# A change to a kernel

A Trainium2 kernel in raw Bass. Each change is traced through the code before it is run; then its result is given, and at the end why.

## The inputs

From the reference program:

~~~python
D_MODEL = 2048
BATCH = 1
SEQ = 256
DEPTH = 1
MIX_WIDTH = D_MODEL
RWKV_WIDTH = MIX_WIDTH // 2
RWKV_HEAD = 64
RWKV_HEADS = RWKV_WIDTH // RWKV_HEAD
DECAY_LORA = 64
AAA_LORA = 64
GATE_LORA = 160
RWKV_LN_EPS = 64e-5
ATT_WIDTH = MIX_WIDTH - RWKV_WIDTH
ATT_HEAD = 128
ATT_HEADS = ATT_WIDTH // ATT_HEAD
ATT_KV_HEADS = 2
IDX_HEADS = 16
IDX_HEAD = 64
TOPK_MAX = 256
Q_BLOCK = 128
ROPE_THETA = 500000.0
N_MEM = 256
CROSS_HEADS = 4
CROSS_HEAD = 128
D_FF = 4 * D_MODEL
NORM_EPS = 1e-5
RWKV_SPLITS = (RWKV_WIDTH, RWKV_WIDTH, RWKV_WIDTH, DECAY_LORA, AAA_LORA, GATE_LORA)
ATT_SPLITS = (ATT_WIDTH, ATT_KV_HEADS * ATT_HEAD, ATT_KV_HEADS * ATT_HEAD,
              IDX_HEADS * IDX_HEAD, IDX_HEAD, IDX_HEADS)
RWKV_COLS = sum(RWKV_SPLITS)
ATT_COLS = sum(ATT_SPLITS)
IN_COLS = RWKV_COLS + ATT_COLS
GRID_W = 64
CTX_LEN = 256
N_MIXERS = 3
N_MOD = 6
EPS = 1e-6
NEG_INF = -1e30
D_FF_2 = 5632
FFN_CONV = 3
CHUNK = 128
A_WIDTH = 2 * D_MODEL
A_GROUPS = 16
NA_HEADS = 16
def setup_inputs(seed=0):
    out = dict(first_inputs(seed))
    for name, value in second_inputs(seed + 1).items():
        if name != "x":
            out[name + "_2"] = value
    return out
def setup_inputs(seed=0):
    import zlib
    import numpy as np
    out = dict(_drawn_inputs(seed))
    spreads = {}
    factors = {'a0': 3.11,
     'k_k': 3.615,
     'lnx_w': 5.928,
     'lnx_b': 6.297,
     'norm_cross': 8.0,
     'norm_mem': 8.0,
     'norm_mlp': 7.546,
     'ffn_conv_b_2': 5.219}
    for name, (base, spread) in spreads.items():
        noise = np.random.default_rng([zlib.crc32(name.encode()), seed]).standard_normal(out[name].shape)
        drawn = base * np.exp(spread * noise) if base else spread * noise
        out[name] = jnp.asarray(drawn.astype(out[name].dtype))
    for name, factor in factors.items():
        out[name] = (out[name] * factor).astype(out[name].dtype)
    return out
~~~

## The kernel

This version passes the check below. Parts that the changes do not touch are left out, as marked.

~~~python
from contextlib import ExitStack
import numpy as np
import concourse.bass as bass
from concourse import mybir
F32 = mybir.dt.float32
F32R = mybir.dt.float32r
I32 = mybir.dt.int32
U8 = mybir.dt.uint8
ALU = mybir.AluOpType
ACT = mybir.ActivationFunctionType
AX_X = mybir.AxisListType.X
P = 128
T = 256
D = 2048
DC = D // P
# ... lines 16 to 23 left out
EPS_1 = 1e-5
# ... lines 25 to 28 left out
IDX_SCALE = 16 ** -0.5 * 64 ** -0.5
# ... lines 30 to 32 left out
COL = {}
# ... lines 34 to 39 left out
    COL[_name] = _n
    _n += _w
NPAR = _n
NT = 47
T_LORA, T_QI, T_Q, T_KA, T_VA, T_K, T_R, T_V = 0, 3, 11, 19, 21, 23, 31, 39
T_KI, R_KI, R_WI = 2, 32, 96
MU_OF = {T_R: 0, T_K: 8, T_V: 16, T_LORA: 24}
MIXED = [0, 1, 2] + list(range(T_K, NT))
C_HALF = float(np.exp(-0.5))
TW = T + 1
C_ID, C_ONES, C_BLK1, C_BLK64, C_ROPE, C_ROPEI, C_DUP, C_DUPR = range(8)
class Steps:
    def __init__(self, sems, names, later=None):
        self.sems, self.names, self.next = sems, names.split(), [0] * len(sems)
        self.later = later.split() if later else self.names
        assert sorted(self.names) == sorted(self.later)
    def order(self, i):
        return self.later if i else self.names
    def wait(self, eng, g, i, name):
        eng.wait_ge(self.sems[g], len(self.names) * i + self.order(i).index(name) + 1)
    def done(self, ins, g, name):
        i, k = divmod(self.next[g], len(self.names))
        assert self.order(i)[k] == name, (self.order(i)[k], name)
        self.next[g] += 1
        ins.then_inc(self.sems[g], 1)
def make_mixers(nc, at, sem, A, K, e):
    proj, par, col, one, ps, ident, act_in = (e[x] for x in "proj par col one ps ident act_in".split())
# ... lines 67 to 84 left out
    W = 9 * K
    OP = OR + 36 * K
# ... lines 87 to 89 left out
    tb = temps("tb", [P, 2, T], OT0, 6 * K, OP, W)
# ... lines 91 to 118 left out
    OW = e["O_ACT"] + 16 * K
    tab = at("tab", [P, 4, T], OW)
# ... lines 121 to 124 left out
    ki2 = at("ki2", [P, T], OA)
# ... lines 126 to 128 left out
    bias = at("bias", [P, 384], e["O_HL"] + 8 * K)
    wi = at("wi", [P, 2, 16], e["O_HL"] + 9 * K + 512)
# ... lines 131 to 145 left out
    YT = steps("tail_t", "mu va vb")
    lw_in, lw2_in, mk_in, pos_in = sem("lw_in"), sem("lw2_in"), sem("mk_in"), sem("pos_in")
    swapped, kd_in, rt_zero = [sem(f"swapped{g}") for g in range(4)], sem("kd_in"), sem("rt_zero")
    SWAPPED = {}
    for g, names in enumerate((("r2", "q0", "q2", "k0"), ("r3", "q1", "q3"), ("r0",), ("r1",))):
        n = 0
        for name in names:
            n += 64 if name[0] == "r" else 32
# ... lines 154 to 161 stand in the diff
    JD = Steps([sem("sel_d")], "cp " + " ".join(f"m{r}{b} r{r}{b}" for r in range(8) for b in range(2)) + " eq bi")
    JP = Steps([sem("sel_p")], "c0 c1 d0 d1")
    softmax = lambda k: f"sm{k} ma{k} mb{k} ng{k} "
    HD = Steps([sem("att_d")], "".join(softmax(k) for k in range(4)) + "rc0 rc1 rc2 rc3 " + "".join(
        (softmax(k + 4) if k < 4 else "") + (f"rc{k + 3} " if 1 <= k < 5 else "") + f"lo{k} " for k in range(8)))
    HA = Steps([sem("att_a")], "".join(f"ea{k} eb{k} " for k in range(4)) + "pc0 pc1 h0 " + "".join(
        (f"ea{k + 2} eb{k + 2} " if k < 6 else "") + (f"pc{k} " if k < 8 else "") + f"h{k - 1} " for k in range(2, 9)))
    HT = Steps([sem("att_t")], "s0 s1 s2 s3 s4 s5 s6 s7 pt0 " + "".join((f"pt{k + 1} " if k < 7 else "") + f"o{k} " for k in range(8)))
    HP = Steps([sem("att_p")], " ".join(f"na{k} nb{k}" for k in range(8)))
    RWKV_ALL = len(YD.names) * 4
    def sync(sp):
        for g in lanes:
            sp.wait_ge(YD.sems[g], RWKV_ALL)
    def loads(act):
        act.dma_start(blk[:, :, :], A["const"][:, C_BLK1:C_BLK1 + 2, :]).then_inc(mk_in, 16)
        act.dma_start(mk[:, :, :], A["masks"]).then_inc(mk_in, 16)
    def late_loads(act):
        act.dma_start(lwa0[:, :, :, :], A["lora"][0:2].rearrange("n p b c -> p n b c")).then_inc(lw_in, 16)
    def lora_act(act):
        act.wait_ge(e["sh_done"], 3)
        act.activation(proj[0:64, T_LORA, 1:TW], proj[0:64, T_LORA, 1:TW], ACT.Tanh).then_inc(pre_a, 1)
        act.activation(proj[:, T_LORA + 1, 1:TW], proj[:, T_LORA + 1, 1:TW], ACT.Sigmoid).then_inc(pre_a, 1)
        act.activation(proj[0:32, T_LORA + 2, 1:TW], proj[0:32, T_LORA + 2, 1:TW], ACT.Sigmoid).then_inc(pre_a, 1)
    tiles = lambda n: (proj[:, T_R + n, 1:TW], proj[:, T_K + n, 1:TW], proj[:, T_V + n, 1:TW])
    chunks = lambda x: x.rearrange("p (c t) -> p c t", t=CH)
    swap = lambda x: x.rearrange("p (b c t) -> p c b t", b=2, c=2)
    by_head = lambda x: x.rearrange("p (b h f) -> p h b f", b=2, h=2)
    def swap_rows(eng, name, tile):
        g, half, starts = SWAPPED[name][0], 8 if name[0] == "r" else 16, (0, CH) if name[0] == "r" else (0,)
        for a in starts:
# ... lines 192 to 198 stand in the diff
            sp.dma_start(kd[a:a + CH, 0, :], proj[R_KI:R_KI + CH, T_KI, 1:TW]).then_inc(kd_in, 16)
            for to, fr in ((0, 8), (8, 0)):
                sp.dma_start(kd[a + to:a + to + 8, 1, :], proj[R_KI + fr:R_KI + fr + 8, T_KI, 1:TW]).then_inc(kd_in, 16)
        stream(16, 28)
# ... lines 203 to 209 stand in the diff
            k[0] += 1
            pool.wait_ge(tab_p, k[0])
        two_pi = 2 * np.pi
# ... lines 213 to 216 left out
        for x in (rt[0], rt[1], kd):
            pool.memset(x[:, :, :], 0.0).then_inc(rt_zero, 1)
        pool.dma_start(posi[:, :], A["pos"].to_broadcast([P, T])).then_inc(pos_in, 16)
# ... lines 220 to 225 stand in the diff
        def swap_halves(name, tile, last):
            ID.wait(pool, 0, 0, last)
            swap_rows(pool, name, tile)
        for q in (2, 3, 0, 1):
            link(pool.tensor_scalar(ang, tp[:, 2, :], col("inv_freq", q // 2), None, ALU.mult))
# ... lines 231 to 267 left out
    def bank(i, g, what):
        return ps[:, BANKS[i > 0][what](g), :]
    def spread_bank(i, g):
# ... lines 271 to 422 left out
    def index_scalar(act, n):
# ... lines 424 to 437 left out
        if n == 70:
            ID.wait(act, 0, 0, "k0q")
            act.wait_ge(e["sh_done"], MIXED.index(T_K + 1) + 1)
# ... lines 441 to 449 left out
        if n == 88:
            decays_a(act, 0)
        if n == 96:
# ... lines 453 to 460 stand in the diff
    def index_vector(dve, n):
        def d(name, ins, chain=False):
            ID.done(ins, 0, name)
            if chain:
                ID.wait(dve, 0, 0, name)
        def rope(name, tile, cosine):
            x = proj[:, tile:tile + 2, 1:TW]
            g, landed = SWAPPED[name]
            table = lambda q: tab[:, q:q + 1, :].to_broadcast([P, 2, T])
            dve.wait_ge(swapped[g], landed)
# ... lines 471 to 476 stand in the diff
                for b in range(2):
                    s = slice(0, P) if b == 0 else slice(P, 384)
                    d(f"a{j}{hd}{b}", dve.scalar_tensor_tensor(sc[:, s], rel[j % 2][:, hd, s], wi[:, b, 2 * j + hd:2 * j + hd + 1],
# ... lines 480 to 485 stand in the diff
        if n == 32:
            dve.wait_ge(kd_in, 96)
            d("ki1", dve.tensor_tensor(kd[:, 0, :], kd[:, 0, :], tab[:, 2, :], ALU.mult))
            d("ki2", dve.tensor_tensor(kd[:, 1, :], kd[:, 1, :], tab[:, 3, :], ALU.mult), True)
# ... lines 490 to 501 stand in the diff
                for j in js:
                    add_scores(j)
        if n == 62:
# ... lines 505 to 507 left out
        if n == 72:
            dve.wait_ge(mk_in, 32)
            dve.tensor_scalar(omka, col("k_a", 0, RWT), -1.0, 1.0, ALU.mult, ALU.add).then_inc(pre_d, 1)
# ... lines 511 to 529 left out
    def select(dve, n):
        def jd(name, ins, chain=False):
# ... lines 532 to 545 left out
        if n == 18:
            JD.wait(dve, 0, 0, "r71")
            jd("eq", dve.tensor_scalar(bias[:, :], wk[:, :], -3e38, None, ALU.is_equal), True)
            jd("bi", dve.tensor_scalar(bias[:, :], bias[:, :], 1e30, -1e30, ALU.mult, ALU.add))
    def index_tensor(pe, g, s):
        def scores(j):
            o = score_bank(j)
            for b in range(2):
                for hd in range(2):
                    q = slice(CH * hd, CH * hd + CH)
                    ins = pe.matmul(ps[:, o + hd, b * P:b * P + P * (b + 1)], proj[q, T_QI + j, 1 + b * P:1 + (b + 1) * P],
# ... lines 557 to 563 stand in the diff
                ins = pe.transpose(ps[:, 3, b * P:(b + 1) * P], proj[:, T_KI, 1 + b * P:1 + (b + 1) * P], ident[:, :])
            IT.done(ins, 0, "wt")
        if (g, s) == (4, 0):
            ID.wait(pe, 0, 0, "wi")
        if (g, s) == (4, 3):
            evacuated(4)
            ID.wait(pe, 0, 0, "ki3")
            scores(0)
        if (g, s) == (4, 5):
            ID.wait(pe, 0, 0, "r1q")
            scores(1)
            IA.wait(pe, 0, 0, "rl0")
            scores(2)
        if (g, s) == (5, 0):
            IA.wait(pe, 0, 0, "rl2")
# ... lines 579 to 626 left out
    def pd(dve, i, g, name, ins, chain=False):
# ... lines 628 to 685 left out
        def cd(i, g, name, ins, chain=False):
# ... lines 687 to 733 left out
        def yd_(i, g, name, ins, chain=False):
# ... lines 735 to 767 left out
        def hd_(name, ins, chain=False):
# ... lines 769 to 869 left out
    def spread(pe, out, x):
        for b in range(2):
            for hd in range(2):
                ins = pe.matmul(out[rows(hd), b * P:(b + 1) * P], x[:, 2 * b + hd:2 * b + hd + 1].to_broadcast([P, CH]), ident[:, :],
                         start=True, stop=True)
        return ins
# ... lines 876 to 1122 left out
    return dict(sync=sync, early_swaps=early_swaps, gpsimd=gpsimd, scalar=scalar, vector=vector, tensor=tensor, loads=loads,
                late_loads=late_loads, lora_act=lora_act, index_scalar=index_scalar,
                index_vector=index_vector, index_tensor=index_tensor, lo=HD.sems[0], lo_all=len(HD.names))
def schedule(loop, iters, lens, split, evac, primed=0, ahead=None, aside=None, tail_first=False, early=None, first=None, firsts=3):
    S, R = sum(lens), RING + 1
    due, end = {}, 0
# ... lines 1129 to 1169 left out
def mu_of(j):
    return max((t, j - t + MU_OF[t]) for t in MU_OF if t <= j)[1]
# ... lines 1172 to 1182 left out
        self.n0, self.g0, self.lens, self.iters, self.S = n0, g0, lens, iters, sum(lens)
# ... lines 1184 to 1189 left out
    def tile(self, i, g, t):
        return 4 * self.group(i, g) + t
    def bank(self, g, t):
        return 4 * ((self.g0 + g) % 2) + t
def build(nc, A, out):
    ctx = ExitStack()
    def sem(name):
        return ctx.enter_context(nc.semaphore(name))
    def sems(names):
        return [sem(x) for x in names.split()]
# ... lines 1200 to 1202 left out
    K = 1024
    def at(name, shape, off, dt=F32, end=None):
        size = 4
        for d in shape[1:]:
            size *= d
        assert off + size <= (room if end is None else end), (name, off, size)
        return nc.alloc_sbuf_tensor_at(name, shape, dt, offset=base + off)
    O_RAW, O_HI, O_LO, O_XN, O_ACT, O_P = 16 * K, 32 * K, 48 * K, 64 * K, 96 * K, 128 * K
    O_KV = O_P + (48 * TW * 4 + 31) // 32 * 32
    O_ADA = O_KV + 8 * K
    O_PAR = O_ADA + 8 * K
    O_TMP = O_PAR + (NPAR * 4 + 31) // 32 * 32
# ... lines 1215 to 1218 left out
    xn = at("xn", [P, DC, 2 * T], O_XN, F32R)
    act_in = at("act_in", [P, DC, 2 * T], O_ACT, F32R)
    proj = at("proj", [P, NT, TW], O_P)
    kv = at("kv", [P, 8, T], O_KV)
    adaw = at("adaw", [P, 2, SLOT], O_ADA)
    par = at("par", [P, NPAR], O_PAR)
    hl = at("hl", [P, 4, T], O_TMP)
    tt = at("tt", [P, 4, T], O_TMP + 4 * K)
    ss = at("ss", [P, T], O_TMP + 8 * K)
    rstd = at("rstd", [P, T], O_TMP + 9 * K)
    ident = at("ident", [P, P], O_TMP + 10 * K)
    ones = at("ones", [P, P], O_TMP + 10 * K + 512)
    mod = at("mod", [P, 96 + 2 * DC], O_TMP + 11 * K)
    zero = at("zero", [P, 1], O_TMP + 11 * K + 576)
    memx = at("memx", [P, DC, T], O_KV)
    sqm = at("sqm", [P, 4, T], O_P)
# ... lines 1235 to 1252 left out
    nt = at("nt", [P, 8, 2], O_TMP + 11 * K + 864)
# ... lines 1254 to 1266 left out
    ps = ctx.enter_context(nc.psum_tensor("ps", [P, 8, 512], F32))
    def col(name, j=0, n=1):
        c = COL[name] + j
        return par[:, bass.ds(c, n)] if not isinstance(c, int) else par[:, c:c + n]
    def one(x):
        return x.rearrange("p a c -> p (a c)")
    L, n, g = {}, 0, 0
# ... lines 1274 to 1276 left out
        L[name] = Lin(n, g, lens, it)
# ... lines 1278 to 1283 left out
    FED = ("w_in", "mlp", "a_v", "ffn")
    primed = lambda nm: 2 * RING if nm in FED else RING if nm in AHEAD.values() else int(nm == "mix_out")
    LATE = ("v", "o", "mlp", "a_uo")
# ... lines 1287 to 1294 stand in the diff
    ada_sum, mod_done, c_in, c_done, r_kept = sems("ada_sum mod_done c_in c_done r_kept")
    par_in, const_in, mem_in, mix_in, out_in = sems("par_in const_in mem_in mix_in out_in")
    sq_done, ss_done, stat_done, rt_done, rs_done, rstd_done = sems(
        "sq_done ss_done stat_done rt_done rs_done rstd_done")
    rs2_done, spread_done, xp_done, xh_done, xn_ready = sems("rs2_done spread_done xp_done xh_done xn_ready")
    h_sum, r_done, ah_done, ai_ready, g_done, v_done = sems("h_sum r_done ah_done ai_ready g_done v_done")
    cols_zero, h_normed, fin_done = sems("cols_zero h_normed fin_done")
    nf_in, fg_in, hn_done, sqt_done, scaled_a, scaled_d, turned = sems("nf_in fg_in hn_done sqt_done scaled_a scaled_d turned")
    conv_turned, conv_done, gate_in, based = sems("conv_turned conv_done gate_in based")
    x_t, x_a, x_d = sems("x_t x_a x_d")
    mb_done, sh_done, omu_done = sems("mb_done sh_done omu_done")
    m_t, m_a, m_d = sems("m_t m_a m_d")
    y_done, y_sum, s_done, pads = sems("y_done y_sum s_done pads")
    NORM = {nm: k for k, nm in enumerate(["mix", "mem", "cross", "mlp", "final", "g0", "g1", "out"])}
    SQ, k = {}, 0
    for nm, c in [("mix", 16), ("mem", 16), ("cross", 16), ("mlp", 16)]:
        SQ[nm] = (k, k + c)
# ... lines 1312 to 1327 left out
        return ps[:, L[NEXT[nm]].bank(1, j % 4), 0:T]
    def token_wait(eng, lin, i, g, b):
        if b == 0:
# ... lines 1331 to 1342 stand in the diff
    AI = {"mlp": 0, "a_uo": 64, "ffn": 96, "ffn_tail": 128}
    loaded = []
    def preload(act, func):
        k = len(loaded)
        loaded.append(func)
        act.activation(scr[:, k % 16:k % 16 + 1], zero[:, :], func)
# ... lines 1349 to 1355 stand in the diff
    norm_after = {"mlp": L["mlp"].g0}
    FT = {"ffn": 0, "ffn_tail": 64}
    FC = {"ffn": 0, "ffn_tail": 32}
# ... lines 1359 to 1370 left out
    def cross_exponentials(act):
        for k in range(4):
            XD.wait(act, 0, 0, f"ng{k}")
            for b in range(2):
                XA.done(act.activation(sx[:, k, b, :], score_of(k)[:, b, :], ACT.Exp, bias=stx[:, k, b:b + 1],
                                       scale=nt[:, 7, b:b + 1], accum_out=stx[:, k, 2 + b:3 + b]), 0, f"e{k}{b}")
# ... lines 1377 to 1425 left out
    def cross_values(pe):
        evacuated = lambda b: pe.wait_ge(evac_done, 8 + L["v"].tile(0, 0, 2 * b) + 2)
        def part(k, m):
            return pe.matmul(ps[:, out_bank(k), 0:T], vx[:, k, m, :],
                             pxt[:, k, 2 * m:2 * m + 2, :].rearrange("p a b -> p (a b)"), start=m == 0, stop=m == 1)
# ... lines 1431 to 1439 left out
    v_summed, v_root, v_scaled, w_scaled, mixed, shaped = sems("v_summed v_root v_scaled w_scaled mixed shaped")
# ... lines 1441 to 1481 left out
    def mixing(pe, g, s):
# ... lines 1483 to 1490 left out
        for gr in range(4 * k, 4 * k + 4):
            for q in range(2):
                for c in range(2):
                    ins = pe.matmul(ps[:, mix_bank(k) + gr % 4, (2 * q + c) * P:(2 * q + c + 1) * P],
                                    vtk[:, gr, c, q * P:(q + 1) * P], wsr[c][:, gr, :], start=True, stop=True)
            ins.then_inc(mixed, 1)
# ... lines 1497 to 1506 stand in the diff
              .then_inc(w_landed[r], 16)
        def load_ada(m, r):
            sp.wait_ge(ada_sum, m + 1)
            sp.dma_start(ada_land[r], A["ada"][bass.ds(m, 1), :, :].rearrange("a p c -> (a p) c"))\
              .then_inc(ada_landed[r], 16)
        def stream(n0, n1):
            with sp.Fori(0, (n1 - n0) // 4) as q:
# ... lines 1514 to 1524 stand in the diff
        for r in range(RING):
            load(first + r, r)
        sp.wait_ge(mixer["lo"], mixer["lo_all"])
        def stream_with_ada(n0, m0, count):
            with sp.Fori(0, (count - 4) // 4) as q:
# ... lines 1530 to 1536 left out
        mlp, a_v, uo = L["mlp"], L["a_v"], L["a_uo"]
# ... lines 1538 to 1542 left out
        sp.wait_ge(mixed, 16)
        stream_with_ada(uo.n0 + 64, ADA_MLP + ADA_V, ADA_V)
        stream(L["ffn"].n0, NSLOT)
        for k, (b, c, n, e) in enumerate(OUT):
            sp.wait_ge(scaled_d if e == 0 else scaled_a, 10 + sum(x[3] == e for x in OUT[:k]) + 1)
            sp.dma_start(out[b, :, c:c + n], fin[:, b, c:c + n]).then_inc(out_in, 16)
        sp.wait_ge(out_in, 16 * len(OUT))
    @block.gpsimd
    def _(pool):
        pool.memset(proj[:, :, 0:1], 0.0).then_inc(cols_zero, 1)
        pool.memset(zero[:, :], 0.0).then_inc(cols_zero, 1)
        pool.memset(ones[:, :], 1.0).then_inc(cols_zero, 1)
        def sum_squares(nm):
            n0 = SQ[nm][0]
            if NORM[nm] > 0 and nm != "mem":
# ... lines 1558 to 1565 stand in the diff
                    pool.wait_ge(ss_done, m)
                acc, new, first = (ssm, sqm[:, q % 4, :], q == 0) if nm == "mem" else (ss, tt[:, q % 4, :], q == 0)
                if first:
# ... lines 1569 to 1575 stand in the diff
        def gains_out(k, at):
            pool.wait_ge(ada_sum, 4 + 2 * (at + DC))
            pool.dma_start(gates[k:k + 1, :].rearrange("a (m p) -> p (a m)", p=P), mod[:, at:at + DC],
                           allow_slow_non_contiguous=True).then_inc(gate_in, 16)
        def gains_in(k):
            pool.wait_ge(gate_in, k * GATE_IN + 16)
            pool.dma_start(gate_row[:, :, :].rearrange("p a f -> p (a f)"), gates[k:k + 1, :].to_broadcast([P, D])).then_inc(gate_in, 16)
# ... lines 1583 to 1590 left out
    def _(act):
        loop = looped(act)
        def split(lin):
            def f(i, p):
                r = p % RING
                act.wait_ge(w_landed[r], 16 * (lin.n0 // 4 + i * (lin.S // 4) + p // 4 + 1))
                act.wait_ge(slot_used, lin.slot(i, p) + 1)
                act.activation(whi[:, r, :], raw[:, r, :], ACT.Copy).then_inc(hi_done, 1)
            return f
        def half(lin, i, g, t, last=False):
# ... lines 1601 to 1603 left out
        def squares(src, dst, n0, chunks=range(DC)):
            for j in chunks:
                if j >= 4:
                    act.wait_ge(ss_done, n0 + j - 3)
                act.activation(dst[:, j % 4, :], src[:, j, :], ACT.Square).then_inc(sq_done, 1)
        def norm(nm):
            n = 2 if nm == "final" else 1
            y, x = (nx[:, 1, :], nx[:, 0, :]) if nm == "mem" else (nt[:, 2:2 + n, :], nt[:, 0:n, :])
            act.wait_ge(rt_done, NORM[nm] + n)
            act.activation(y, x, ACT.Sqrt, scale=-2.0).then_inc(rs_done, n)
        def prepare(nm, shift=None, chunks=range(DC), ahead=None):
            dst, x = xn, sqm if nm == "mem" else tt
            for j in chunks:
                if ahead and j in range(3, 14, 2) and (nm == "mix" or j > 4):
                    ahead(0, (j + 1) // 2)
                act.wait_ge(xp_done, XP[nm] + j + 1)
                b = zero[:, :] if shift is None else mod[:, shift + j:shift + j + 1]
                act.activation(dst[:, j, 0:T], x[:, j % 4, :], ACT.Identity, bias=b).then_inc(xh_done, 1)
# ... lines 1622 to 1641 left out
        def token_residual(nm, lin, i, g, b):
# ... lines 1643 to 1654 left out
            if nm == "mlp":
                act.wait_ge(hn_done, 2 * q + b + 1)
                junk = tt[:, 2 * b:2 * b + 2, :].rearrange("p a (c f) -> p (a c) f", f=P)
                act.activation(junk, hn[:, b, :, :], ACT.Square, accum_out=sst[:, 1, b, q:q + 1]).then_inc(sqt_done, 1)
        def high_square(i, m):
            act.wait_ge(r_done, AI["mlp"] + 16 * i + m + 1)
            act.activation(act_in[:, m, 0:T], tt[:, m % 4, :], ACT.Square)
            act.activation(tt[:, m % 4, :], tt[:, m % 4, :], ACT.Square).then_inc(ah_done, 1)
        def high(nm, i, m):
            act.wait_ge(r_done, AI[nm] + 16 * i + m + 1)
            act.activation(act_in[:, m, 0:T], tt[:, m % 4, :], ACT.Copy).then_inc(ah_done, 1)
        def run(nm, evac, aside=None, early=None):
            lin = L[nm]
            schedule(unrolled if nm in ("w_in", "a_v", "a_uo") else loop, lin.iters, lin.lens, split(lin), lambda i, g, t: evac(lin, i, g, t),
                     primed(nm), split(L[AHEAD[nm]]) if nm in AHEAD and nm not in LATE else None, aside, nm in TAIL_FIRST, early,
# ... lines 1670 to 1702 stand in the diff
                    half(lin, i, g, t, j == NT - 1)
# ... lines 1704 to 1710 stand in the diff
            mixer["index_scalar"](act, n)
        run("w_in", w_in, index)
        mixer["scalar"](act, split(L["mix_out"]))
        act.wait_ge(mixer["lo"], mixer["lo_all"])
        act.dma_start(one(cbc[:, :, :]), A["crow"].to_broadcast([P, D])).then_inc(c_in, 16)
# ... lines 1716 to 1874 left out
    def _(dve):
# ... lines 1876 to 1880 left out
        def split(lin):
            def f(i, p):
                r = p % RING
                n = lin.slot(i, p)
                dve.wait_ge(hi_done, n + 1)
                dve.tensor_tensor(wlo[:, r, :], raw[:, r, :], whi[:, r, :].bitcast(F32), ALU.subtract)\
                   .then_inc(lo_done, 1)
            return f
# ... lines 1889 to 1903 left out
        def add(lin, i, g, t, dst, count=1):
            dve.wait_ge(hl_done, lin.tile(i, g, t) + 1)
            dve.tensor_tensor(dst, ps[:, lin.bank(g, t), 0:T], hl[:, t, :], ALU.add).then_inc(evac_done, count)
        def norm(nm, eps, eps_then=None):
# ... lines 1908 to 1943 left out
        def scale_of(nm):
            return ps[:, spread_bank[nm], 0:T]
        def prepare(nm, src, gain, shift=None, chunks=range(DC), ahead=None, at_once=False):
            dst, x = xn, sqm if nm == "mem" else tt
            def low(j):
                dve.wait_ge(xh_done, XP[nm] + j + 1)
                s = zero[:, :] if shift is None else mod[:, shift + j:shift + j + 1]
                dve.scalar_tensor_tensor(dst[:, j, T:2 * T], x[:, j % 4, :], s, dst[:, j, 0:T].bitcast(F32),
                                         ALU.add, ALU.subtract).then_inc(xn_ready, 1)
            for j in chunks:
                r = rstd[:, :] if nm == "mem" else scale_of(nm)
                if j == 0 and nm in SPREADS:
                    dve.wait_ge(spread_done, SPREADS.index(nm) + 1)
                if j >= 4:
                    dve.wait_ge(xn_ready, XP[nm] + j - 3)
                dve.scalar_tensor_tensor(x[:, j % 4, :], src[:, j, :], gain(j), r, ALU.mult, ALU.mult)\
                   .then_inc(xp_done, 1)
                if at_once:
                    low(j)
                elif j and (nm != "mix" or j > 2):
                    low(j - 1)
                if ahead and j in range(2, 15, 2) and (nm == "mix" or j > 4):
                    ahead(0, j // 2)
            if j == DC - 1 and not at_once:
                low(j)
# ... lines 1969 to 2010 left out
        def token_residual(nm, lin, i, g, b):
# ... lines 2012 to 2034 left out
            part = tt[:, 2 * b:2 * b + 2, :].rearrange("p a (c f) -> p (a c) f", f=P)
            dve.tensor_tensor(part, y, gate_row[:, 4 * q:4 * q + 4, :], ALU.mult).then_inc(evac_done, 2)
            dve.wait_ge(evac_done, lin.tile(i, g, 2 * b + 1) + 9)
            dve.tensor_tensor(hq, hq, part, ALU.add).then_inc(h_sum, 1)
# ... lines 2039 to 2043 left out
        def low(nm, i, m):
            dve.wait_ge(ah_done, AI[nm] + 16 * i + m + 1)
            dve.tensor_tensor(act_in[:, m, T:2 * T], tt[:, m % 4, :], act_in[:, m, 0:T].bitcast(F32), ALU.subtract)\
               .then_inc(ai_ready, 1)
        def run(nm, evac, aside=None, early=None):
            lin = L[nm]
# ... lines 2050 to 2095 stand in the diff
        def mem_norm(i, p):
            if p == MEM_AT:
                norm("mem", EPS_1)
            if MEM_AT < p <= MEM_AT + DC:
                prepare("mem", memx, lambda j: col("norm_mem", j), None, [p - MEM_AT - 1])
        run("mix_out", lambda lin, i, g, t: residual("mix_out", i, 0)(g)(t), mem_norm)
        def cross_norm(i, p):
            if p == CROSS_AT:
                norm("cross", EPS_1)
            if 5 <= p <= 8:
                for j in range(4 * (p - 5), 4 * (p - 4)):
                    dve.wait_ge(xh_done, XP["cross"] + j + 1)
                    dve.scalar_tensor_tensor(act_in[:, j, T:2 * T], h[:, j, :], col("norm_cross", j), act_in[:, j, 0:T].bitcast(F32),
                                             ALU.mult, ALU.subtract).then_inc(xn_ready, 1)
# ... lines 2110 to 2158 left out
                dve.tensor_copy(rstd[:, :], scale_of("mlp")).then_inc(r_kept, 1)
# ... lines 2160 to 2251 left out
    def _(pe):
        pe.sem_inc(slot_used, RING)
        def group(lin, i, g, x, ready, aside=None, tiles=4):
# ... lines 2255 to 2319 left out
        def group_by_token(lin, i, g, x, ready=None, aside=None):
# ... lines 2321 to 2349 left out
        def turn(nm, js):
            for j in js:
                if j < DC:
                    pe.wait_ge(scaled_a, SN[nm] + piece_of(j) + 1)
                    pe.wait_ge(scaled_d, SN[nm] + piece_of(j) + 1)
                    if j >= 4:
                        pe.wait_ge(xp_done, XP[nm] + j - 3)
# ... lines 2357 to 2361 left out
        def run(nm, x, ready, aside=None):
            lin = L[nm]
            def body(i, _):
                for g in range(len(lin.lens)):
                    xx, rd = (x(g), ready(i, g)) if callable(x) else (x, ready)
                    group(lin, i, g, xx, rd, aside)
            for i in range(lin.iters):
# ... lines 2369 to 2375 stand in the diff
                pe.matmul(ps[:, b, 0:T], ones[:, :], ssm[:, :], start=True, stop=True).then_inc(stat_done, 1)
                return
            k1 = SQ[nm][1]
            def part(x, j, start=False, stop=False):
                for c in range(2):
                    ins = pe.matmul(ps[:, b + c, 0:1], x[:, c * P:(c + 1) * P], ones[:, 0:1], start=start, stop=stop)
                    if j is not None and c == 0:
# ... lines 2383 to 2394 stand in the diff
            pe.wait_ge(rstd_done, RS[nm])
            for c in range(2):
                ins = pe.transpose(ps[:, b, c * P:(c + 1) * P], nt[:, 4, c:c + 1].to_broadcast([P, P]), ident[:, :])
            ins.then_inc(spread_done, 1)
        pe.wait_ge(cols_zero, 3)
        def warm(n, bank=stat_bank["mix"] + 2):
            for _ in range(n):
                pe.matmul(ps[:, bank, 0:P], ones[:, :], ones[:, :], start=True, stop=True)
        def warm_until(count, lin, before, behind):
            pe.wait_ge(evac_done, 8 + 4 * (lin.g0 - 1))
# ... lines 2405 to 2428 stand in the diff
                pe.wait_ge(mixer["lo"], mixer["lo_all"] - 1)
            if (g, s) == (0, 7):
                pe.wait_ge(mixer["lo"], mixer["lo_all"])
            if (g, s) == (1, 3):
                pe.wait_ge(evac_done, 9 + L["mix_out"].tile(0, 0, 1))
                stat("mem")
            if (g, s) == (2, 0):
                pe.wait_ge(rt_done, NORM["mem"] + 1)
# ... lines 2437 to 2441 left out
        pe.wait_ge(rt_done, NORM["cross"] + 1)
# ... lines 2443 to 2477 left out
        lin = L["mlp"]
# ... lines 2479 to 2487 left out
        lin = L["a_v"]
# ... lines 2489 to 2508 left out
        for nm in ("ffn", "ffn_tail"):
# ... lines 2510 to 2520 left out
def _slots(w, groups):
    rows = w.shape[0]
    outs = []
    for cols in groups:
        parts = [w[:, a:b] for a, b in cols]
# ... lines 2526 to 2532 left out
def _arrays(x):
    f = {k: np.asarray(v) for k, v in x.items()}
    w_in = f["w_in"][0]
# ... lines 2536 to 2556 left out
    stream = np.concatenate(s, 0)
    ada = np.ascontiguousarray(f["ada_w_2"][0].reshape(2, SLOT, 96, P).transpose(2, 0, 3, 1)).reshape(192, P, SLOT)
    par = np.zeros((P, NPAR), np.float32)
# ... lines 2560 to 2571 left out
    mu = f["rwkv_mu"][0]
# ... lines 2573 to 2583 left out
    const = np.zeros((P, 8, P), np.float32)
# ... lines 2585 to 2619 left out
def kernel(**inputs):
# ... lines 2621 to 2624 left out
    A = {k: nc.dram_tensor(f"in_{k}", v.shape, mybir.dt.from_np(v.dtype), kind="ExternalInput").ap()
# ... lines 2626 to 2631 left out
~~~

## The check

Each version is built for the chip and then run in the instruction-level simulator with its race detector on. The run must end, and the outputs must be finite and agree with the reference within bounds. A version can fail by a data race, a semaphore race, a deadlock, NaN or inf, wrong values, a read of memory that it has not written, or a refusal by the build. The simulator fills memory that was never written with NaN and refuses most reads of bytes that still belong to an earlier tile.

## Change 1, to the kernel above

~~~diff
--- before.py
+++ after.py
@@ -154,8 +154,8 @@
             SWAPPED[name] = (g, n)
     pre_d, pre_a, tab_p = sem("pre_d"), sem("pre_a"), sem("tab_p")
     scored = lambda *js: "".join(f"a{j}{hd}{b} " for j in js for hd in range(2) for b in range(2))
-    ID = Steps([sem("index_d")], "r0u r0t r0q r1u r1t r1q ki1 ki2 ki3 wi z r2u r2t r2q " + scored(0) + "r3u r3t r3q " +
-               scored(1, 2) + "q0u q0t q0q " + scored(3) + "q1u q1t q1q " + scored(4, 5) + "q2u q2t q2q " + scored(6) +
+    ID = Steps([sem("index_d")], "tb1 r0u r0t r0q r1u r1t r1q ki1 ki2 ki3 wi z r2u r2t r2q " + scored(0) + "r3u r3t r3q " +
+               scored(1, 2) + "tb0 q0u q0t q0q " + scored(3) + "q1u q1t q1q " + scored(4, 5) + "q2u q2t q2q " + scored(6) +
                "q3u q3t q3q " + scored(7) + "k0u k0t k0q")
     IA = Steps([sem("index_a")], "s2 s3 s0 s1 rl0 rl1 rl2 rl3 rl4 rl5 rl6 rl7 vt")
     IT = Steps([sem("index_t")], "wt h0 h1 h2 h3 h4 h5 h6 h7 vt")
@@ -192,7 +192,8 @@
             for to, fr in ((a, a + half), (a + half, a)):
                 eng.dma_start(rt[g % 2][to:to + half, :, :], proj[fr:fr + half, tile:tile + 2, 1:TW]).then_inc(swapped[g], 16)
     def early_swaps(sp, stream):
-        stream(4, 16)
+        stream(8, 16)
+        loads(sp)
         sp.wait_ge(rt_zero, 3)
         sp.wait_ge(e["evac_done"], 8 + 4)
         for a in (0, CH):
@@ -203,7 +204,7 @@
         sp.wait_ge(e["evac_done"], 8 + 8)
         swap_rows(sp, "r0", T_QI)
         swap_rows(sp, "r1", T_QI + 2)
-    def gpsimd(pool):
+    def gpsimd(pool, sum_squares):
         k = [0]
         def link(ins):
             ins.then_inc(tab_p, 1)
@@ -220,6 +221,7 @@
         pool.wait_ge(pos_in, 16)
         pool.wait_ge(e["par_in"], 16)
         pool.wait_ge(e["xn_ready"], 16)
+        sum_squares("mix")
         link(pool.tensor_copy(tp[:, 2, :], posi[:, :]))
         ang, rnd = tp[:, 0, :], tp[:, 1, :]
         evacuated = lambda n: pool.wait_ge(e["evac_done"], 8 + 4 * n)
@@ -453,8 +455,11 @@
             turned_a(act, 0)
         if n == 63:
             IT.wait(act, 0, 0, "vt")
-            IA.done(act.activation(proj[:, T_VA:T_VA + 2, 1:TW], ps[:, 1, :].rearrange("p (a b) -> p a b", a=2), ACT.Copy),
-                    0, "vt")
+            for b in range(2):
+                ins = act.activation(proj[:, T_VA:T_VA + 2, 1 + b * P:1 + (b + 1) * P],
+                                     ps[:, 1, :].rearrange("p (a b c) -> p a b c", a=2, b=2)[:, :, b, :], ACT.Copy,
+                                     scale=e["nt"][:, 4, b:b + 1])
+            IA.done(ins, 0, "vt")
     def score_bank(j):
         k, late = (4, 5, 6)[(j > 2) + (j > 5)], j in (1, 2, 4, 5, 7)
         return 4 * ((k - 1) % 2) + (2 if not late or j in (2, 5) else 0)
@@ -471,6 +476,9 @@
             d(name + "u", dve.tensor_tensor(x, x, table(cosine), ALU.mult))
             d(name + "t", dve.tensor_tensor(rt[g % 2][:, :, :], rt[g % 2][:, :, :], table(cosine + 1), ALU.mult), True)
             d(name + "q", dve.tensor_tensor(x, x, rt[g % 2][:, :, :], ALU.add))
+        def scaled_tables(k):
+            d(f"tb{k}", dve.tensor_tensor(tab[:, 2 * k:2 * k + 2, :], tab[:, 2 * k:2 * k + 2, :],
+                                          e["rstd"][:, :].unsqueeze(1).to_broadcast([P, 2, T]), ALU.mult), True)
         def add_scores(j):
             IA.wait(dve, 0, 0, f"rl{j}")
             for hd in range(2):
@@ -480,6 +488,7 @@
                                                                sc[:, s], ALU.mult, ALU.add), b == 1)
         if n == 30:
             IA.wait(dve, 0, 0, "s3")
+            scaled_tables(1)
             rope("r0", T_QI, 2)
         if n == 31:
             rope("r1", T_QI + 2, 2)
@@ -490,12 +499,17 @@
             d("ki3", dve.tensor_tensor(ki2[:, :], kd[:, 0, :], kd[:, 1, :], ALU.add))
         if n == 33:
             IT.wait(dve, 0, 0, "wt")
-            d("wi", dve.tensor_scalar(wi[:, :, :], ps[:, 3, 0:T].rearrange("p (a b) -> p a b", a=2)[:, :, R_WI:R_WI + 16], IDX_SCALE,
-                                      None, ALU.mult))
+            for b in range(2):
+                ins = dve.tensor_scalar(wi[:, b, :], ps[:, 3, b * P + R_WI:b * P + R_WI + 16], IDX_SCALE, e["nt"][:, 4, b:b + 1],
+                                        ALU.mult, ALU.mult)
+            d("wi", ins)
             d("z", dve.memset(sc[:, :], 0.0), True)
         for at_n, name, tile, table in ((38, "r2", T_QI + 4, 2), (40, "r3", T_QI + 6, 2), (46, "q0", T_Q, 0),
                                         (48, "q1", T_Q + 2, 0), (54, "q2", T_Q + 4, 0), (56, "q3", T_Q + 6, 0)):
             if n == at_n:
+                if name == "q0":
+                    IA.wait(dve, 0, 0, "s1")
+                    scaled_tables(0)
                 rope(name, tile, table)
         for at_n, js in ((39, (0,)), (41, (1, 2)), (47, (3,)), (49, (4, 5)), (55, (6,)), (57, (7,))):
             if n == at_n:
@@ -557,7 +571,7 @@
                                     ki2[q, 0:P * (b + 1)], start=True, stop=True)
             IT.done(ins, 0, f"h{j}")
         evacuated = lambda n: pe.wait_ge(e["evac_done"], 8 + 4 * n)
-        if (g, s) == (3, 2):
+        if (g, s) == (3, 5):
             evacuated(3)
             pe.wait_ge(pre_a, 3)
             for b in range(2):
@@ -1287,8 +1301,8 @@
     THEN = {"o": "mlp", "mlp": "a_v", "a_uo": "ffn"}
     TAIL_FIRST = ("v", "o", "mlp", "a_uo")
     w_landed = [sem(f"w_landed{r}") for r in range(RING)]
-    x_in = [sem(f"x_in{q}") for q in range(5)]
-    xsq_a, xsq_d, xsum_d, xsum_t = sems("xsq_a xsq_d xsum_d xsum_t")
+    x_in = [sem(f"x_in{q}") for q in range(8)]
+    gains_mix_in, r_mix_kept, times_r = sems("gains_mix_in r_mix_kept times_r")
     ada_landed = [sem(f"ada_landed{r}") for r in range(4)]
     hi_done, lo_done, slot_used, tile_done, hl_done, evac_done = sems(
         "hi_done lo_done slot_used tile_done hl_done evac_done")
@@ -1331,12 +1345,13 @@
             eng.wait_ge(tile_done, 3 * lin.group(i, g) + 3)
         else:
             eng.wait_ge(slot_used, lin.slot(i, lin.ends[g]) + RING)
-    stat_bank = {nm: L[ph].bank(0, 0) for nm, ph in [("mix", "w_in"), ("mlp", "mlp")]}
+    stat_bank = {"mix": L["w_in"].bank(1, 0), "mlp": L["mlp"].bank(0, 0)}
     stat_bank["mem"], stat_bank["cross"] = L["mix_out"].bank(0, 1), L["q"].bank(0, 0)
     SPREADS = ["mix", "mlp"]
     spread_bank = {nm: 4 - 4 * (stat_bank[nm] // 4) + 1 for nm in SPREADS}
     stat_bank["mlp"] = L["mlp"].bank(1, 0)
     spread_bank["mlp"] = stat_bank["mlp"] + 2
+    spread_bank["mix"] = stat_bank["mix"] + 2
     RS = {"mix": 4, "mem": 8, "cross": 12, "mlp": 16, "g0": 22, "g1": 26, "out": 30}
     def sums_h(nm, i):
         return nm != "ffn" and isinstance(i, int) and i == L[nm].iters - 1
@@ -1349,7 +1364,7 @@
     def apart(eng):
         eng.nop(nofuse=True)
     mixer = make_mixers(nc, at, sem, A, K, dict(O_HI=O_HI, O_ACT=O_ACT, O_KV=O_KV, proj=proj, par=par,
-                                                col=col, one=one, ps=ps, ident=ident, act_in=act_in,
+                                                col=col, one=one, ps=ps, ident=ident, act_in=act_in, rstd=rstd, nt=nt,
                                                 evac_done=evac_done, apart=apart, preload=preload, memx=memx, mem_in=mem_in, par_in=par_in,
                                                 O_HL=O_TMP, O_RAW=O_RAW, O_ADA=O_ADA, xn_ready=xn_ready, sh_done=sh_done,
                                                 p_done=8 + 4 * 12))
@@ -1497,10 +1512,10 @@
     block = ctx.enter_context(nc.Block())
     @block.sync
     def _(sp):
-        for q, (a, b) in enumerate(((0, 4), (4, 8), (8, 12), (12, 14), (14, 16))):
-            sp.dma_start(h[:, a:b, :], A["xT"][:, a:b, :]).then_inc(x_in[q], 16)
-        sp.wait_ge(x_in[2], 16)
-        sp.dma_start(ident[:, :], A["const"][:, C_ID, :]).then_inc(const_in, 16)
+        first_cols = COL["norm_mix"] + DC
+        sp.dma_start(par[:, 0:first_cols], A["par"][:, 0:first_cols]).then_inc(gains_mix_in, 16)
+        def load_x(q):
+            sp.dma_start(h[:, 2 * q:2 * q + 2, :], A["xT"][:, 2 * q:2 * q + 2, :]).then_inc(x_in[q], 16)
         def load(n, r):
             sp.wait_ge(lo_done, n + 1)
             sp.dma_start(raw[:, r, :], A["stream"][bass.ds(n, 1), :, :].rearrange("a p c -> (a p) c"))\
@@ -1514,11 +1529,19 @@
                 for r in range(4):
                     load(n0 + 4 * q + r, r)
         first = L["mix_out"].n0
-        load(0, 0)
-        sp.dma_start(par[:, :], A["par"]).then_inc(par_in, 16)
-        for r in range(1, 4):
+        for r in range(4):
+            load_x(r)
             load(r, r)
-        mixer["loads"](sp)
+        load_x(4)
+        load_x(5)
+        load(4, 0)
+        load_x(6)
+        load(5, 1)
+        load_x(7)
+        load(6, 2)
+        sp.dma_start(par[:, first_cols:NPAR], A["par"][:, first_cols:NPAR]).then_inc(par_in, 16)
+        load(7, 3)
+        sp.dma_start(ident[:, :], A["const"][:, C_ID, :]).then_inc(const_in, 16)
         mixer["early_swaps"](sp, stream)
         stream(28, first)
         mixer["sync"](sp)
@@ -1558,8 +1581,7 @@
                 pool.wait_ge(stat_done, 1 if nm == "cross" else NORM[nm])
             if nm == "mem":
                 pool.wait_ge(stat_done, 1)
-                pool.sem_inc(ss_done, 16)
-            for m in range(n0, SQ[nm][1] - (0 if nm in ("mem", "cross") else 4)):
+            for m in range(n0, SQ[nm][1] - (4 if nm == "mlp" else 0)):
                 q = m - n0
                 pool.wait_ge(sq_done, m + 1)
                 if m:
@@ -1569,7 +1591,7 @@
                     pool.tensor_copy(acc[:, :], new).then_inc(ss_done, 1)
                 else:
                     pool.tensor_tensor(acc[:, :], acc[:, :], new, ALU.add).then_inc(ss_done, 1)
-        mixer["gpsimd"](pool)
+        mixer["gpsimd"](pool, sum_squares)
         sum_squares("mem")
         sum_squares("cross")
         sum_squares("mlp")
@@ -1670,33 +1692,25 @@
                      split(L[THEN[nm]]) if nm in THEN else None, 3 if nm == "o" else 2)
         act.wait_ge(cols_zero, 2)
         preload(act, ACT.Sqrt)
-        for q in range(4):
-            buf = (tt, hl)[q % 2]
-            act.wait_ge(x_in[q], 16)
-            if q >= 2:
-                act.wait_ge(xsum_t, 2 * q - 2)
-            for t in (0, 1, 2) if q < 3 else (0, 2):
-                if q == 3 and t == 2:
-                    act.wait_ge(x_in[4], 16)
-                act.activation(buf[:, t, :], h[:, 4 * q + t, :], ACT.Square).then_inc(xsq_a, 1)
-        act.sem_inc(sq_done, 16)
-        norm("mix")
-        split(L["w_in"])(0, 0)
-        prepare("mix", chunks=range(2))
-        split(L["w_in"])(0, 1)
-        prepare("mix", chunks=range(2, DC), ahead=split(L["w_in"]))
-        act.wait_ge(par_in, 16)
+        act.wait_ge(gains_mix_in, 16)
+        for s in range(8):
+            act.wait_ge(x_in[s], 16)
+            for j in (2 * s, 2 * s + 1):
+                act.activation(xn[:, j, 0:T], h[:, j, :], ACT.Identity, bias=zero[:, :], scale=col("norm_mix", j)).then_inc(xh_done, 1)
+            split(L["w_in"])(0, s)
+        def previous(j):
+            c = MIXED.index(j)
+            if c >= 4:
+                act.wait_ge(sh_done, c - 3)
+            act.wait_ge(times_r, c + 1)
+            r = slice(0, R_KI if j == T_KI else P)
+            act.activation(tt[r, c % 4, :], proj[r, j, 0:T], ACT.Identity, bias=zero[r, :], scale=col("mu", mu_of(j))[r])\
+               .then_inc(mb_done, 1)
         def w_in(lin, i, g, t):
             def before(t):
                 j = 8 * i + 4 * g + t
-                if j in MIXED:
-                    c = MIXED.index(j)
-                    if c >= 4:
-                        act.wait_ge(sh_done, c - 3)
-                    act.wait_ge(evac_done, lin.tile(i, g, t) + 9)
-                    r = slice(0, R_KI if j == T_KI else P)
-                    act.activation(tt[r, c % 4, :], proj[r, j, 0:T], ACT.Identity, bias=zero[r, :], scale=col("mu", mu_of(j))[r])\
-                       .then_inc(mb_done, 1)
+                if j in MIXED[3:]:
+                    previous(j)
             def high_half(t):
                 j = 8 * i + 4 * g + t
                 if j < NT:
@@ -1704,7 +1718,15 @@
             staged(t, high_half, before)
         def index(i, p):
             n = 16 * i + p
-            if n == 20:
+            if 8 <= n < 16:
+                squares(h, tt, 0, range(2 * n - 16, 2 * n - 14))
+            if n == 24:
+                act.wait_ge(par_in, 16)
+                norm("mix")
+            if n == 27:
+                for j in MIXED[:3]:
+                    previous(j)
+            if n == 30:
                 mixer["lora_act"](act)
             if n == 60:
                 mixer["late_loads"](act)
@@ -2050,46 +2072,57 @@
             schedule(unrolled if nm in ("w_in", "mlp", "a_v", "a_uo") else loop, lin.iters, lin.lens, split(lin), lambda i, g, t: evac(lin, i, g, t),
                      primed(nm), split(L[AHEAD[nm]]) if nm in AHEAD and nm not in LATE else None, aside, nm in TAIL_FIRST, early,
                      split(L[THEN[nm]]) if nm in THEN else None, 3 if nm == "o" else 2)
-        for q in range(4):
-            buf = (tt, hl)[q % 2]
-            dve.wait_ge(x_in[q], 16)
-            for k, t in enumerate((1, 3) if q == 3 else (3,)):
-                if q == 3 and t == 3:
-                    dve.wait_ge(x_in[4], 16)
-                dve.tensor_tensor(buf[:, t, :], h[:, 4 * q + t, :], h[:, 4 * q + t, :], ALU.mult).then_inc(xsq_d, 1)
-                if q == 3:
-                    dve.wait_ge(xsq_d, 4 + k)
-                    dve.wait_ge(xsq_a, 10 + k)
-                    dve.tensor_tensor(buf[:, 2 * k, :], buf[:, 2 * k, :], buf[:, t, :], ALU.add).then_inc(xsum_d, 1)
-            if q < 3:
-                for k in range(2):
-                    dve.wait_ge(xsq_a, 3 * q + 2 + k)
-                    dve.wait_ge(xsq_d, q + 1)
-                    dve.tensor_tensor(buf[:, 2 * k, :], buf[:, 2 * k, :], buf[:, 2 * k + 1, :], ALU.add).then_inc(xsum_d, 1)
-        norm("mix", EPS_1)
-        dve.wait_ge(par_in, 16)
-        prepare("mix", h, lambda j: col("norm_mix", j), chunks=range(1), at_once=True)
-        prepare("mix", h, lambda j: col("norm_mix", j), chunks=range(1, 2), at_once=True)
-        split(L["w_in"])(0, 0)
-        prepare("mix", h, lambda j: col("norm_mix", j), chunks=range(2, DC), ahead=split(L["w_in"]))
+        dve.wait_ge(gains_mix_in, 16)
+        for s in range(8):
+            for j in (2 * s, 2 * s + 1):
+                dve.wait_ge(xh_done, j + 1)
+                dve.scalar_tensor_tensor(xn[:, j, T:2 * T], h[:, j, :], col("norm_mix", j), xn[:, j, 0:T].bitcast(F32),
+                                         ALU.mult, ALU.subtract).then_inc(xn_ready, 1)
+            split(L["w_in"])(0, s)
+        dve.sem_inc(xp_done, 16)
         dve.wait_ge(cols_zero, 2)
-        dve.tensor_scalar(col("omu", 0, 27), col("mu", 0, 27), -1.0, 1.0, ALU.mult, ALU.add).then_inc(omu_done, 1)
-        dve.wait_ge(omu_done, 1)
+        def mixed(j):
+            dve.wait_ge(mb_done, MIXED.index(j) + 1)
+            r = slice(0, R_KI if j == T_KI else P)
+            x = proj[r, j, 1:TW]
+            dve.scalar_tensor_tensor(x, x, col("omu", mu_of(j))[r], tt[r, MIXED.index(j) % 4, :], ALU.mult, ALU.add)\
+               .then_inc(sh_done, 1)
+        def by_rstd(j):
+            r = slice(0, R_KI if j == T_KI else P)
+            dve.wait_ge(evac_done, j + 9)
+            dve.tensor_tensor(proj[r, j, 1:TW], proj[r, j, 1:TW], rstd[r, :], ALU.mult).then_inc(times_r, 1)
+        def norm_beside(n):
+            if n == 8:
+                dve.wait_ge(par_in, 16)
+                dve.tensor_scalar(col("omu", 0, 27), col("mu", 0, 27), -1.0, 1.0, ALU.mult, ALU.add).then_inc(omu_done, 1)
+                dve.wait_ge(omu_done, 1)
+            if n == 24:
+                norm("mix", EPS_1)
+            if n == 27:
+                dve.wait_ge(spread_done, 1)
+                dve.tensor_copy(rstd[:, :], scale_of("mix")).then_inc(r_mix_kept, 1)
+                dve.wait_ge(r_mix_kept, 1)
+                for j in MIXED[:3]:
+                    by_rstd(j)
+            if n == 28:
+                for j in MIXED[:3]:
+                    mixed(j)
         def w_in(lin, i, g, t):
             def mix(t):
                 j = 8 * i + 4 * g + t
-                if j in MIXED:
-                    dve.wait_ge(mb_done, MIXED.index(j) + 1)
-                    r = slice(0, R_KI if j == T_KI else P)
-                    x = proj[r, j, 1:TW]
-                    dve.scalar_tensor_tensor(x, x, col("omu", mu_of(j))[r], tt[r, MIXED.index(j) % 4, :], ALU.mult, ALU.add)\
-                       .then_inc(sh_done, 1)
+                if j in MIXED[3:]:
+                    mixed(j)
             def whole(t):
                 j = 8 * i + 4 * g + t
                 if j < NT:
                     add(lin, i, g, t, proj[:, j, 1:TW], 2 if j == NT - 1 else 1)
+                if j in MIXED[3:]:
+                    by_rstd(j)
             staged(t, whole, mix)
-        run("w_in", w_in, lambda i, p: mixer["index_vector"](dve, 16 * i + p))
+        def beside_w_in(i, p):
+            norm_beside(16 * i + p)
+            mixer["index_vector"](dve, 16 * i + p)
+        run("w_in", w_in, beside_w_in)
         dve.wait_ge(sh_done, len(MIXED))
         mixer["vector"](dve, split(L["mix_out"]))
         dve.wait_ge(mem_in, 16)
@@ -2369,7 +2402,7 @@
                 body(i, i == lin.iters - 1)
         def stat(nm, after=None, parts=("ss", 12, 13, 14, 15)):
             b = stat_bank[nm]
-            pe.wait_ge(ss_done, SQ[nm][1] - (0 if nm in ("mem", "cross") else 4))
+            pe.wait_ge(ss_done, SQ[nm][1] - (4 if nm == "mlp" else 0))
             if after is not None:
                 pe.wait_ge(evac_done, 4 * after + 2)
             if nm == "mem":
@@ -2383,12 +2416,12 @@
                         ins.then_inc(ss_done, 1)
                 return ins
             if "ss" in parts:
-                ins = part(ss, None, True, nm == "cross")
-            for j in range(12, 16) if nm != "cross" else ():
+                ins = part(ss, None, True, nm != "mlp")
+            for j in range(12, 16) if nm == "mlp" else ():
                 if j in parts:
                     pe.wait_ge(sq_done, k1 - 15 + j)
                     ins = part(tt[:, j % 4, :], j, False, j == 15)
-            if nm == "cross" or 15 in parts:
+            if nm != "mlp" or 15 in parts:
                 ins.then_inc(stat_done, 1)
         def spread(nm):
             b = spread_bank[nm]
@@ -2405,24 +2438,22 @@
             warm(before, lin.bank(0, 3))
             pe.wait_ge(rt_done, count)
             warm(behind, lin.bank(0, 3))
-        warm(12)
-        for k in range(8):
-            pe.wait_ge(xsum_d, k + 1)
-            x = (tt, hl)[k // 2 % 2][:, 2 * (k % 2), :]
-            for c in range(2):
-                ins = pe.matmul(ps[:, stat_bank["mix"] + c, 0:1], x[:, c * P:(c + 1) * P], ones[:, 0:1], start=k == 0, stop=k == 7)
-            ins.then_inc(stat_done if k == 7 else xsum_t, 1)
-            if k in (1, 3, 5):
-                warm(3)
-        warm(5)
-        pe.wait_ge(const_in, 16)
-        spread("mix")
-        warm(7)
+        warm(20)
         lin = L["w_in"]
+        def beside_w_in(g, s):
+            if (g, s) == (2, 3):
+                pe.wait_ge(evac_done, 8 + 4 * 2)
+                stat("mix")
+            if (g, s) == (2, 6):
+                pe.wait_ge(const_in, 16)
+                spread("mix")
+            if (g, s) == (3, 0):
+                pe.wait_ge(r_mix_kept, 1)
+            mixer["index_tensor"](pe, g, s)
         for i in range(lin.iters):
             for g in range(2):
                 group(lin, i, g, xn, (xn_ready, XP["mix"]) if i + g == 0 else None,
-                      lambda g, s: mixer["index_tensor"](pe, 2 * i + g, s), min(4, NT - 8 * i - 4 * g))
+                      lambda g, s: beside_w_in(2 * i + g, s), min(4, NT - 8 * i - 4 * g))
         mixer["tensor"](pe)
         def mem_norm(g, s):
             if (g, s) == (0, 0):
~~~

### Trace

1. Hunks in order.
- `ID` gains "tb1" at the front and "tb0" before "q0u".
- `early_swaps` streams 8 to 16 instead of 4 to 16, then calls `loads(sp)`.
- `gpsimd` takes `sum_squares` and runs it for "mix" after `xn_ready` 16.
- "vt": two Copies out of PSUM bank 1, scaled by `nt[:, 4, b]`.
- `scaled_tables(k)` multiplies `tab` by `rstd` at n 30 and 46.
- "wi": two writes per token block, scaled by `nt[:, 4, b]`.
- The transposes move from (3, 2) to (3, 5).
- `x_in` has 8 semaphores; `gains_mix_in`, `r_mix_kept` and `times_r` are new, the `xsq`/`xsum` ones removed.
- The mix stat bank becomes `bank(1, 0)`, the spread bank stat + 2.
- `rstd` and `nt` are passed to the mixer.
- Sync loads: `par` in two parts, `x` in eight.
- Pool squares: 16 real increments for mix. ACT, DVE and PE: `xn` holds x times gain only; the norm runs beside w_in and `rstd` multiplies the projections later.

2. Load order and the first trips. ACT waits `gains_mix_in`, then `x_in[s]`, writes `xn[:, j, 0:T]`; DVE waits `xh_done` j + 1, writes the low half and increments `xn_ready`. For s = 0, j is 0 and 1; for s = 7, 14 and 15. `split(0, s)` for s = 4 needs `slot_used` 5: four from `pe.sem_inc(slot_used, RING)`, one from slot 0, which needs early chunks already made. Sync loads slots 0 to 7, then `stream(8, 16)`: no slot is loaded twice or skipped. Does any reader of the second `par` part run before it lands? `omu` and ACT's norm wait `par_in`, as Pool does. `col("norm_mix")` ends at `first_cols`. This place holds.

3. Counts of squares. ACT at n 8 to 15 squares chunks 2n − 16 and 2n − 15 into `tt[:, j % 4]`, waiting `ss_done` j − 3 from j = 4. Pool, for m 0 to 15, waits `sq_done` m + 1 and increments `ss_done`. The removed `act.sem_inc(sq_done, 16)` and `pool.sem_inc(ss_done, 16)` are replaced by 16 real increments each, so mem still begins at 16. `stat("mix")` waits `ss_done` 16. `dve.sem_inc(xp_done, 16)` stands in for the 16 removed gains. Counts agree.

4. PSUM banks. With g0 = 0, mix's stat banks are 4 and 5 and its spread bank is 6. Group 2 uses 0 to 3. At (2, 3) PE waits `evac_done` 8 + 8, so tiles 4 to 7 have left banks 4 to 7. Group 3 takes 4 to 7 back after `pe.wait_ge(r_mix_kept, 1)` at (3, 0), which follows DVE's copy out of bank 6. The body of `group`, and so the exact place of the callback, is left out; nothing printed speaks against it.

5. Can the norm deadlock beside the stream? Splitting slot 24 needs 21 slots used, so slot 20 = (2, 4), past stat at (2, 3); slot 27 needs slot 23, the last before (3, 0), where PE waits for `r_mix_kept`. ACT's n = 30 needs slot 26 = (3, 2), before (3, 5), where PE waits `pre_a` 3; n = 33 on DVE needs slot 29 = (3, 5). The three first mixed tiles: DVE `times_r` 1 to 3 at n 27, ACT `mb_done` 1 to 3 at 27, DVE `mixed` at 28, `sh_done` 3 for `lora_act` at 30. These close without a cycle.

6. Operands. The vt read is [P, 2, 128] out of bank 1, the output [P, 2, 128], the scale a [P, 1] of tokens; ScalarE takes a per-partition scale. The "wi" scale is likewise one value per token partition. `tab` times `rstd` is [P, 2, T] with a broadcast. All in SBUF or PSUM that the engine may read.

7. Now the lifetime of `rstd`. Earlier, mix read its scale from PSUM through `scale_of`; now DVE runs `dve.tensor_copy(rstd[:, :], scale_of("mix"))` at n = 27, and `rstd` must stay whole until the last mixed tile, j = 46, and through "tb0" at n = 46. What else lies there? `rstd = at("rstd", [P, T], O_TMP + 9 * K)` covers bytes 9216 to 10240 of the TMP area: 256 columns of 4 bytes. The mixer is given `O_HL=O_TMP`. `wi = at("wi", [P, 2, 16], e["O_HL"] + 9 * K + 512)` covers 9728 to 9856, that is 128 bytes. So `wi` is exactly columns 128 to 159 of `rstd`. `bias` at 8 K, 1536 bytes, covers `ss` and columns 0 to 127 of `rstd`.

8. Is `wi` written while `rstd` is live? At n = 33 DVE runs `dve.tensor_scalar(wi[:, b, :], ps[:, 3, ...], IDX_SCALE, e["nt"][:, 4, b:b + 1], ...)` for b 0 and 1. That is after the copy at 27, after the three `by_rstd` at 27 and after "tb1" at 30. Later readers follow. `by_rstd(j)` for `MIXED[3:]`, j = 23 to 46, multiplies `proj[r, j, 1:TW]` by `rstd[r, :]`. Tile 23 lies in group 5, whose slots are 40 to 47, so its evacuation comes after slot 33. "tb0" at n = 46 reads `rstd` too. No printed line writes `rstd` again between. Neither `wi` nor `rstd` is moved in the diff.

9. Consequence by value. For j = 23 the columns 128 to 159 of the key tile, tokens 128 to 159, are multiplied by a projection times 1/32 times a rstd, differing per partition, in place of the token's 1/rms. The same holds for all k, r and v tiles of the RWKV branch and for the q/k rope tables 0 and 1. The numbers are finite and of another size and sign, so 32 of the 256 tokens go wrong, and the recurrence carries them on. `wi` itself stays right, since nothing writes `rstd` after it in this phase.

10. Would the race detector speak first? Writer and readers are all DVE. The "wi" increment is followed by "z" with `chain=True`, and `ID.wait` for "z" needs the count that includes "wi", so the later reads are ordered after at least the second write; the first write, b = 0, carries no increment but precedes it on the strictly FIFO VectorE queue. The earlier reads in "tb1" are chained, and the `by_rstd` reads at 27 are followed through `times_r`, `mb_done` and `sh_done`. The overwritten bytes are thus read in a defined order, as initialised floats: no NaN and no unwritten read.

11. `bias` is written at n = 18 of `select`, which runs after w_in, once the mixed tiles are done (`dve.wait_ge(sh_done, len(MIXED))` before `mixer["vector"]`). `sc` is left out, so its place is not judged. `ss` is read by PE at (2, 3) before anything printed reuses it.

12. Weighing. The only fault followed to its end is the overlap of `wi` with columns 128 to 159 of `rstd`, certain on every schedule, since the order on DVE is fixed. Waits, banks and counts close on the printed lines, apart from the hidden body of `group`. The forecast is a run that ends, with finite outputs that differ from the reference well beyond the bounds.

Verdict before the run: it gives wrong values (chance of passing: 4 in 100).

### Result

The version read memory that it had not written, or went out of bounds.

~~~text
RuntimeError: Attempt to read data for sbuf tensor rstd_62 (id: 20) accessed memory that's potentially conflicting with
  - wi_205 (line 1223, 
~~~

## Trying a fix

Steps 7 and 8 found this overlap: the message's `rstd_62` is `rstd`, and `wi_205` is `wi`, first written at n = 33. Line 1223 belongs to `wi`'s entry, where the text is cut. `wi` needs 128 bytes outside the live `rstd`; the gap behind `proj` offers them.

~~~diff
--- before.py
+++ after.py
@@ -128,5 +128,5 @@
     rt = lane("rt", [P, 2, T], OA + 4 * K, 2 * K)
     bias = at("bias", [P, 384], e["O_HL"] + 8 * K)
-    wi = at("wi", [P, 2, 16], e["O_HL"] + 9 * K + 512)
+    wi = at("wi", [P, 2, 16], e["O_KV"] - 512)
     m8 = at("m8", [P, 2, 8], e["O_HL"] + 9 * K + 640)
     OT = O1 + 20 * K
~~~

`proj` ends 47 * 257 * 4 = 48316 bytes past `O_P`, and `O_KV` lies at 49344. `wi` then takes 48832 to 48960, clear of `rstd` and of `proj`. `bias` still covers half of `rstd`, but is written only after all mixed tiles. The risks are a left-out tensor in that gap, and a later fault that the refused read hid, such as a race among the new waits. A pass is likelier than not. Chance of passing: 77 in 100.

The patched version failed with a data race.

~~~text
RaceCondition: Single-core race (core 0)
WRITE(m8_206) without proper synchronization with prior op READ(rstd_62) which is DVE instruction #203, but this WRITE is only synchronized with DVE instructions through #202.
Prior Instruction I-7031 : DVE TensorTensor wait:S[evac_done]>=37 out=[dt.float32@proj_55_set+7197:[[12079, 128], [1, 256]]] in=[dt.float32@proj_55_set+7197:[[12079, 128], [1, 256]], dt.float32@rstd_62_set:[[256, 128], [1, 256]]] op=AluOpType.mult  update:S[times_r]++1
Current Instruction I-7032 : DVE Max out=[dt.float32@m8_206_set:[[16, 128], [1, 8]]] in=[dt.float32@wk_201_set:[[384, 128], [1, 128]]]  update:S[sel_d]++1
~~~

### A second try, on top of the first

The first cause was right but its patch fell short: `wi` is gone from the message, and a second tenant of the same bytes shows. The reader I-7031 waits `evac_done` 37, so `by_rstd(28)`: 28 * 257 + 1 = 7197, the offset in `proj`. The next instruction, I-7032, is DVE's Max into `m8`, counted on `sel_d`. `select` thus starts inside w_in, against step 11, and nothing waits for the read of `rstd`. The place of `m8` is left out; it likely follows `wi`. The printed `bias` covers `rstd` columns 0 to 127 and would be written by `select` as well. The change's copy into `rstd` set this off. The kept scale needs 1024 bytes of its own; moving it clears `wi`, `m8` and `bias` together, so `wi` goes back.

~~~diff
--- before.py
+++ after.py
@@ -128,5 +128,5 @@
     rt = lane("rt", [P, 2, T], OA + 4 * K, 2 * K)
     bias = at("bias", [P, 384], e["O_HL"] + 8 * K)
-    wi = at("wi", [P, 2, 16], e["O_KV"] - 512)
+    wi = at("wi", [P, 2, 16], e["O_HL"] + 9 * K + 512)
     m8 = at("m8", [P, 2, 8], e["O_HL"] + 9 * K + 640)
     OT = O1 + 20 * K
@@ -1241,4 +1241,5 @@
     ss = at("ss", [P, T], O_TMP + 8 * K)
     rstd = at("rstd", [P, T], O_TMP + 9 * K)
+    mix_rstd = at("mix_rstd", [P, T], O_KV - K)
     ident = at("ident", [P, P], O_TMP + 10 * K)
     ones = at("ones", [P, P], O_TMP + 10 * K + 512)
@@ -1365,5 +1366,5 @@
         eng.nop(nofuse=True)
     mixer = make_mixers(nc, at, sem, A, K, dict(O_HI=O_HI, O_ACT=O_ACT, O_KV=O_KV, proj=proj, par=par,
-                                                col=col, one=one, ps=ps, ident=ident, act_in=act_in, rstd=rstd, nt=nt,
+                                                col=col, one=one, ps=ps, ident=ident, act_in=act_in, rstd=mix_rstd, nt=nt,
                                                 evac_done=evac_done, apart=apart, preload=preload, memx=memx, mem_in=mem_in, par_in=par_in,
                                                 O_HL=O_TMP, O_RAW=O_RAW, O_ADA=O_ADA, xn_ready=xn_ready, sh_done=sh_done,
@@ -2091,5 +2092,5 @@
             r = slice(0, R_KI if j == T_KI else P)
             dve.wait_ge(evac_done, j + 9)
-            dve.tensor_tensor(proj[r, j, 1:TW], proj[r, j, 1:TW], rstd[r, :], ALU.mult).then_inc(times_r, 1)
+            dve.tensor_tensor(proj[r, j, 1:TW], proj[r, j, 1:TW], mix_rstd[r, :], ALU.mult).then_inc(times_r, 1)
         def norm_beside(n):
             if n == 8:
@@ -2101,5 +2102,5 @@
             if n == 27:
                 dve.wait_ge(spread_done, 1)
-                dve.tensor_copy(rstd[:, :], scale_of("mix")).then_inc(r_mix_kept, 1)
+                dve.tensor_copy(mix_rstd[:, :], scale_of("mix")).then_inc(r_mix_kept, 1)
                 dve.wait_ge(r_mix_kept, 1)
                 for j in MIXED[:3]:
~~~

`proj` ends 48316 bytes past `O_P`; `mix_rstd` takes 48320 to 49344, just below `O_KV`, so it fits with four bytes to spare. The copy, both table products and every `by_rstd` use it, and no printed mixer tensor shares it. No count changes. The first try already used 128 bytes of this gap without complaint. The risks are a left-out tensor in the rest of the gap and a later fault still hidden, such as `bias` over `ss`. Chance of passing: 80 in 100.

The patched version passed the check.

The passing run confirms that `mix_rstd` clears both stops: the kept scale has its own 1024 bytes, and no wait is added. The gap behind `proj` rested on left-out lines, and no hunk was run alone; the patched version was not run on a chip. The first forecast's "is written only after all mixed tiles" is unsupported: the second message shows `select` already writing `m8` right after `by_rstd(28)`. The second try's "The place of `m8` is left out" is false: both diffs print it as an unchanged line, `e["O_HL"] + 9 * K + 640`. Its 64 bytes follow `wi` and are columns 160 to 175 of `rstd`.

## Why change 1 failed

The check refuses most reads of bytes that another tile wrote last; that rule stopped the failing version. It comes before any comparison of values.

A second rule stopped the first try. A Vector write over bytes that an earlier Vector instruction reads through another buffer has to be ordered after that read by a wait or an explicit drain. Here both instructions are on Vector, and their order in the queue did not satisfy the race detector.

Before the change neither rule bore on these lines. The mix scale was read out of PSUM by `scale_of`, so no copy in `rstd` had to outlive the write of `wi` or the start of `select`.

By the code a chip would be harmed: at least 32 tokens would be scaled by index weights in place of their rstd (not run).

The trace in hindsight. Steps 7 and 8 found the first overlap and the live readers, with the right bytes and columns. The error is in step 10: "The overwritten bytes are thus read in a defined order, as initialised floats: no NaN and no unwritten read." It leaves out that the check also "refuses most reads of bytes that still belong to an earlier tile". `rstd` and `wi` are two separate `at(...)` allocations, so the rule applies. Steps 9 and 12 therefore describe values that the simulator never let the kernel reach.

Step 11 is wrong where it says that `select` "runs after w_in, once the mixed tiles are done". The first try's run shows a write of `select` with tiles 29 to 46 still to be multiplied. The step thereby cleared `bias`, and the tenants of `rstd` were not searched further. Step 9's "32 of the 256 tokens" is therefore too few: the Max of the second message also writes columns 160 to 167 of `rstd`, which the later `by_rstd` calls would read.

Step 1's "two writes per token block" is loose: the loop over b makes one write of `wi` for each of the two token blocks.

To carry over. When a change lengthens the life of a buffer placed at a fixed offset, list every other allocation over its bytes and any write to them between its write and its last read. If one is found, and the write and the reads are all by compute instructions, forecast a stop by the check ahead of wrong values: a race at the write if neither a wait nor an explicit drain puts it behind the earlier reads, otherwise, where the next read of those bytes through the long-lived buffer is ordered behind that write, in most cases a refusal of that read. Give the two uses separate bytes; where there are several tenants, moving the long-lived buffer clears them together.
